# A change to a kernel

A Trainium2 kernel in Tile. Each change is traced through the code before it is run; then its result is given, and at the end why.

## The inputs

From the reference program:

~~~python
D_MODEL = 1024
BATCH = 1
SEQ = 256
DEPTH = 2
GRID_W = 64
CTX_LEN = 256
N_MIXERS = 2
N_A_LAYERS = (DEPTH + 1) // 2
N_B_LAYERS = DEPTH // 2
N_DENSE_LAYERS = (DEPTH + 1) // 2
N_MOE_LAYERS = DEPTH // 2
EPS = 1e-6
NEG_BIG = -1e30
HG_HEADS = 8
HG_DK = 128
HG_DV = D_MODEL // HG_HEADS
HG_FDIM = HG_HEADS * HG_DK
HG_IN_DIM = 3 * HG_FDIM + 2 * D_MODEL
HG_CHUNK = 32
SW_HEADS = 16
SW_KV_HEADS = 4
SW_GROUP = SW_HEADS // SW_KV_HEADS
SW_HEAD_DIM = 64
SW_Q_DIM = SW_HEADS * SW_HEAD_DIM
SW_KV_DIM = SW_KV_HEADS * SW_HEAD_DIM
SW_WINDOW = 128
SW_BLOCK = 128
ROPE_THETA = 10000.0
D_FF = 2816
N_EXPERTS = 8
TOP_K = 2
D_EXPERT = 3584
kernel_name = 'hybrid_hgrn2_swa_moe_diffusion_trunk'
_drawn_inputs = setup_inputs
def setup_inputs(seed: int = 0) -> dict:
    key = jax.random.key(seed)
    ks = jax.random.split(key, 20)
    d = D_MODEL
    nrm = lambda k, shape, s: jax.random.normal(k, shape, jnp.float32) * s
    return {
        'x': nrm(ks[0], (BATCH, SEQ, d), 1.0),
        'c': nrm(ks[1], (BATCH, d), 1.0),
        'ctx': nrm(ks[2], (BATCH, CTX_LEN, d), 1.0),
        'c_ctx': nrm(ks[3], (d,), 1.0),
        'w_mod': nrm(ks[4], (DEPTH, d, 6 * d), 0.5 * d ** -0.5),
        'b_mod': nrm(ks[5], (DEPTH, 6 * d), 0.01),
        'hg_w_in': nrm(ks[6], (N_A_LAYERS, d, HG_IN_DIM), d ** -0.5),
        'hg_lb_logits': nrm(ks[7], (N_A_LAYERS, 2, HG_FDIM), 1.0),
        'hg_norm_w': 1.0 + nrm(ks[8], (N_A_LAYERS, HG_DV), 0.1),
        'hg_w_out': nrm(ks[9], (N_A_LAYERS, d, d), d ** -0.5),
        'sw_w_qkv': nrm(ks[10], (N_B_LAYERS, d, SW_Q_DIM + 2 * SW_KV_DIM), d ** -0.5),
        'sw_q_norm': 1.0 + nrm(ks[11], (N_B_LAYERS, SW_HEAD_DIM), 0.1),
        'sw_k_norm': 1.0 + nrm(ks[12], (N_B_LAYERS, SW_HEAD_DIM), 0.1),
        'sw_sink': nrm(ks[13], (N_B_LAYERS, SW_HEADS), 1.0),
        'sw_w_out': nrm(ks[14], (N_B_LAYERS, SW_Q_DIM, d), SW_Q_DIM ** -0.5),
        'ff_w_gate_up': nrm(ks[15], (N_DENSE_LAYERS, d, 2 * D_FF), d ** -0.5),
        'ff_w_down': nrm(ks[16], (N_DENSE_LAYERS, D_FF, d), D_FF ** -0.5),
        'moe_router': nrm(ks[17], (N_MOE_LAYERS, d, N_EXPERTS), d ** -0.5),
        'moe_w_gate_up': nrm(ks[18], (N_MOE_LAYERS, N_EXPERTS, d, 2 * D_EXPERT), d ** -0.5),
        'moe_w_down': nrm(ks[19], (N_MOE_LAYERS, N_EXPERTS, D_EXPERT, d), D_EXPERT ** -0.5),
    }
def setup_inputs(seed=0):
    import zlib
    import numpy as np
    out = dict(_drawn_inputs(seed))
    spreads = {}
    factors = {'sw_q_norm': 8.0, 'sw_k_norm': 8.0, 'sw_sink': 8.0}
    for name, (base, spread) in spreads.items():
        noise = np.random.default_rng([zlib.crc32(name.encode()), seed]).standard_normal(out[name].shape)
        drawn = base * np.exp(spread * noise) if base else spread * noise
        out[name] = jnp.asarray(drawn.astype(out[name].dtype))
    for name, factor in factors.items():
        out[name] = (out[name] * factor).astype(out[name].dtype)
    return out
~~~

## The kernel

This version passes the check below. Parts that the changes do not touch are left out, as marked.

~~~python
from contextlib import ExitStack
import numpy as np
import concourse.bass as bass
import concourse.tile as tile
from concourse import mybir
F32 = mybir.dt.float32
F32R = mybir.dt.float32r
I32 = mybir.dt.int32
U32 = mybir.dt.uint32
AF = mybir.ActivationFunctionType
ALU = mybir.AluOpType
AX = mybir.AxisListType
PSUM = bass.MemoryType.PSUM
P = 128
D = 1024
KB = D // P
NT = 512
NCTX = 256
EPS = 1e-6
HEADS = 8
LEVELS = (1, 2, 4, 8, 16, 32, 64)
FB = 22
SW_H = 16
NE = 8
DE = 3584
EB = DE // P
EC = DE // 512
BIG = 3.0e38
def view(ap, off, dims):
    return bass.AP(tensor=ap.tensor, offset=ap.offset + off, ap=[list(ap.ap[0])] + [list(d) for d in dims])
class Trunk:
    def __init__(self, tc, ctx, ins, out):
        self.tc, self.nc, self.ins, self.out, self.ctx = tc, tc.nc, ins, out, ctx
        self.const = ctx.enter_context(tc.tile_pool(name="const", bufs=1))
        self.stream = ctx.enter_context(tc.tile_pool(name="stream", bufs=2))
        self.resident = ctx.enter_context(ExitStack())
        self.xp, self.hp, self.work = (self.pool(self.resident, n, "right") for n in ("xp", "hp", "work"))
        self.slots = {"raw": [(self.stream, 3)], "whi": [(self.stream, 2)], "wlo": [(self.stream, 2)]}
        self.turn = {"raw": 0, "whi": 0, "wlo": 0}
    def pool(self, es, name, side=None):
        return es.enter_context(self.tc.tile_pool(name=name, bufs=1, side=side, reuse_waits="tile"))
    def banks(self, es, **tags):
        self.ps = es.enter_context(self.tc.tile_pool(name="ps", bufs=1, space=PSUM, reuse_waits="tile"))
        self.tags = tags
    def bank(self, tag):
        return self.ps.tile([P, NT], F32, name="ps_" + tag, tag=tag, bufs=self.tags[tag])
    def more(self, pool, **bufs):
        for tag, n in bufs.items():
            self.slots[tag].append((pool, n))
            self.turn[tag] = 0
    def slot(self, tag, dtype):
        at = self.turn[tag]
        self.turn[tag] = (at + 1) % sum(n for _, n in self.slots[tag])
        for pool, n in self.slots[tag]:
            if at < n:
                return pool.tile([P, 2048], dtype, name=tag, tag=tag, bufs=n)
            at -= n
    def fewer(self):
        for tag in self.slots:
            self.slots[tag] = self.slots[tag][:1]
            self.turn[tag] = 0
    def raw(self, src, n):
        t = self.slot("raw", F32)
        self.nc.sync.dma_start(t[:, :n], src)
        return t[:, :n]
    def split_into(self, hi, lo, x):
        self.nc.scalar.activation(hi, x, AF.Copy)
        self.nc.vector.tensor_tensor(lo, x, hi.bitcast(F32), op=ALU.subtract)
    def weights(self, src, n):
        r = self.raw(src, n)
        hi, lo = self.slot("whi", F32R), self.slot("wlo", F32R)
        self.split_into(hi[:, :n], lo[:, :n], r)
        return hi[:, :n], lo[:, :n]
    def mm3(self, out, l, r, first, last):
        mm = self.nc.tensor.matmul
        mm(out, l[0], r[0], start=first, stop=False)
        mm(out, l[0], r[1], start=False, stop=False)
        mm(out, l[1], r[0], start=False, stop=last)
    def setup(self):
        nc = self.nc
        c = self.const
        self.ident = c.tile([P, P], F32, name="ident")
        nc.sync.dma_start(self.ident, self.ins["ident"])
        ct = c.tile([P, KB, 2], F32, name="ct")
        nc.sync.dma_start(ct, self.ins["cT"])
        self.x = self.xp.tile([P, KB, NT], F32, name="x")
        for d in range(0, KB, 4):
            nc.sync.dma_start(self.x[:, d:d + 4], self.ins["xT"][:, d:d + 4])
        self.bmod = c.tile([P, 2, 48], F32, name="bmod")
        nc.sync.dma_start(self.bmod, self.ins["bmod"])
        self.ones = c.tile([P, P], F32, name="ones")
        nc.vector.memset(self.ones, 1.0)
        self.cs = c.tile([P, KB, 32], F32, name="cs")
        nc.vector.memset(self.cs, 0.0)
        sg = c.tile([P, KB, 2], F32, name="sg")
        nc.scalar.activation(sg, ct, AF.Sigmoid)
        nc.vector.tensor_tensor(self.cs[:, :, 0:2], ct, sg, op=ALU.mult)
        self.warm = c.tile([P, 2], F32, name="warm")
        nc.vector.memset(self.warm, EPS)
        self.mod = [c.tile([P, 48, 2], F32, name=f"mod{i}") for i in range(2)]
    def modulation(self, cc):
        nc = self.nc
        part = self.bank("a")
        for kh in range(2):
            w = self.raw(self.ins["wmod0"][cc, kh], 2048).rearrange("p (k n) -> p k n", k=4)
            for j in range(4):
                nc.tensor.matmul(part[32 * j:32 * j + 32, :], self.cs[:, kh * 4 + j, :], w[:, j, :],
                                 start=(kh == 0), stop=(kh == 1), tile_position=(0, 32 * j))
        psb = self.work.tile([P, NT], F32, name="psb", tag="w2", bufs=6)
        nc.scalar.copy(psb, part)
        def finish():
            tr = self.bank("a")
            for f in range(4):
                nc.tensor.transpose(tr[:, f * P:(f + 1) * P], psb[:, f * P:(f + 1) * P], self.ident)
            m = self.mod[0][:, cc * 4:cc * 4 + 4, :]
            nc.vector.tensor_reduce(m, tr.rearrange("p (f j m) -> p f m j", f=4, j=4)[:, :, 0:2, :], axis=AX.X, op=ALU.add)
            self.modbias(0, cc * 4, 4)
        return finish
    def modbias(self, layer, f, n):
        m = self.mod[layer][:, f:f + n, :]
        b = self.bmod[:, layer, f:f + n].unsqueeze(2).to_broadcast([P, n, 2])
        self.nc.vector.tensor_tensor(m, m, b, op=ALU.add)
        if f // 8 in (1, 4):
            self.nc.vector.tensor_scalar(m, m, 1.0, None, op0=ALU.add)
    def modulation1(self, c):
        nc = self.nc
        w = self.raw(self.ins["wmod1"][c], 2048).rearrange("p (b k) -> p b k", b=2)
        for b in range(2):
            for who in range(2):
                nc.vector.scalar_tensor_tensor(self.junk, w[:, b], 1.0, self.crow[:, who], op0=ALU.mult, op1=ALU.mult,
                                               accum_out=self.mod[1][:, 2 * c + b, who:who + 1])
        self.modbias(1, 2 * c, 2)
    def mcol(self, layer, part, d, who):
        return self.mod[layer][:, part * 8 + d, who:who + 1]
    def squares(self, d, c0=0):
        nc, w = self.nc, self.work
        n = NT - c0
        sq = w.tile([P, NT], F32, name="sq", tag="w2", bufs=6)
        nc.scalar.activation(sq[:, :n], self.x[:, d, c0:], AF.Square)
        if d == 0:
            self.sqacc = sq
        elif d < KB - 1:
            nc.vector.tensor_tensor(self.sqacc[:, :n], self.sqacc[:, :n], sq[:, :n], op=ALU.add)
        else:
            nc.scalar.activation(self.warm[:, 1:2], self.warm[:, 0:1], AF.Abs_reciprocal_sqrt)
            ssq = self.bank("c")
            nc.tensor.matmul(ssq[:, :n], self.ones, self.sqacc[:, :n], start=True, stop=False)
            nc.tensor.matmul(ssq[:, :n], self.ones, sq[:, :n], start=False, stop=True)
            self.rstd = w.tile([P, NT], F32, name="rstd", tag="w2", bufs=6)
            ms = w.tile([P, NT], F32, name="ms", tag="w2", bufs=6)
            tmp = w.tile([P, NT], F32, name="nt", tag="w2", bufs=6)
            self.rsqrt(self.rstd[:, :n], ssq[:, :n], 1.0 / D, ms[:, :n], tmp[:, :n])
    def rsqrt(self, out, x, scale, ms, tmp):
        nc = self.nc
        nc.scalar.activation(out, x, AF.Abs_reciprocal_sqrt, scale=scale, bias=self.warm[:, 0:1])
        nc.vector.tensor_scalar(ms, x, scale, EPS, op0=ALU.mult, op1=ALU.add)
        nc.vector.tensor_tensor(tmp, out, out, op=ALU.mult)
        nc.vector.scalar_tensor_tensor(tmp, tmp, -0.5, ms, op0=ALU.mult, op1=ALU.mult)
        nc.vector.scalar_tensor_tensor(out, tmp, 1.5, out, op0=ALU.add, op1=ALU.mult)
    def modulated(self, layer, part, c0=0, emit=None):
        nc = self.nc
        n = NT - c0
        if not emit:
            hi = self.hp.tile([P, KB, NT], F32R, name="hhi", tag="hhi")
            lo = self.hp.tile([P, KB, NT], F32R, name="hlo", tag="hlo")
        halves = [(NCTX, NT, 0)] if c0 else [(0, NCTX, 1), (NCTX, NT, 0)]
        for d in range(KB):
            t = self.work.tile([P, NT], F32, name="nrm", tag="w2", bufs=6)
            for a, b, who in halves:
                u = t[:, a - c0:b - c0]
                scale, shift = self.mcol(layer, part + 1, d, who), self.mcol(layer, part, d, who)
                nc.vector.scalar_tensor_tensor(u, self.x[:, d, a:b], scale, self.rstd[:, a - c0:b - c0], op0=ALU.mult, op1=ALU.mult)
                if emit:
                    nc.vector.tensor_scalar(u, u, shift, None, op0=ALU.add)
                else:
                    nc.scalar.activation(hi[:, d, a:b], u, AF.Identity, bias=shift)
                    nc.vector.scalar_tensor_tensor(lo[:, d, a:b], u, shift, hi[:, d, a:b].bitcast(F32), op0=ALU.add, op1=ALU.subtract)
            if emit:
                emit(d, t[:, :n])
        return None if emit else (hi, lo)
    def residual(self, layer, part, d, y, c0=0):
        for a, b, who in ([(NCTX, NT, 0)] if c0 else [(0, NCTX, 1), (NCTX, NT, 0)]):
            self.nc.vector.scalar_tensor_tensor(self.x[:, d, a:b], y[:, a - c0:b - c0], self.mcol(layer, part, d, who),
                                                self.x[:, d, a:b], op0=ALU.mult, op1=ALU.add)
    def hgrn2(self):
        nc, ins = self.nc, self.ins
        with ExitStack() as es:
            self.banks(es, a=5, b=2, c=1)
            done = [self.modulation(cc) for cc in range(4)]
            for f in done:
                f()
            for d in range(KB):
                self.squares(d)
            h = self.modulated(0, 0)
            hw = self.pool(es, "hw")
            masks = hw.tile([P, 5, 32], mybir.dt.uint8, name="masks")
            nc.vector.tensor_copy(masks, self.raw(ins["masks"], 160).rearrange("p (l t) -> p l t", l=5))
            normw = hw.tile([P, P], F32, name="normw")
            nc.sync.dma_start(normw, ins["normw"])
            lg = hw.tile([P, 2, HEADS], F32, name="lg")
            nc.sync.dma_start(lg, ins["lb"])
            ex = hw.tile([P, 2, HEADS], F32, name="lex")
            lb = hw.tile([P, 2, HEADS], F32, name="lbd")
            om = hw.tile([P, 2, HEADS], F32, name="lom")
# ... lines 205 to 208 left out
            nc.vector.tensor_tensor(lb, ex, ex, op=ALU.subtract)
            nc.vector.tensor_scalar(om, lb, -1.0, 1.0, op0=ALU.mult, op1=ALU.add)
            V, G = [None] * 4, [None] * 4
            rT = hw.tile([P, HEADS, NT], F32, name="rT")
            def tok_major(src, c):
                acc = [self.bank("a") for _ in range(2)]
                w = [t.rearrange("p (k n) -> p k n", k=KB) for t in self.weights(src[c], 2048)]
                for i in range(4):
                    for k in range(KB):
                        self.mm3(acc[i // 2][:, i % 2 * 256:i % 2 * 256 + 256], [t[:, k, i * P:(i + 1) * P] for t in h],
                                 [t[:, k, :] for t in w], k == 0, k == KB - 1)
                return acc
            def values(c):
                V[c] = hw.tile([P, 4, 256], F32, name="V", tag="V", bufs=2)
                for i, a in enumerate(tok_major(ins["wv"], c)):
                    nc.scalar.copy(V[c][:, 2 * i:2 * i + 2].rearrange("p a b -> p (a b)"), a)
            def out_gate(c):
                G[c] = hw.tile([P, 4, 256], F32, name="G", tag="G", bufs=2)
                for i, a in enumerate(tok_major(ins["wg"], c)):
                    sg = hw.tile([P, NT], F32, name="gsg", tag="sig", bufs=4)
                    nc.scalar.activation(sg, a, AF.Sigmoid)
                    nc.vector.tensor_tensor(sg, a, sg, op=ALU.mult)
                    nc.gpsimd.tensor_tensor(G[c][:, 2 * i:2 * i + 2].rearrange("p a (h v) -> p (a h) v", h=2),
                                            sg.rearrange("p (h v) -> p h v", h=4),
                                            normw.unsqueeze(1).to_broadcast([P, 4, P]), op=ALU.mult)
            def project(hd):
                acc = [self.bank("a") for _ in range(3)]
                for kh in range(2):
                    w = [t.rearrange("p (k n) -> p k n", k=4) for t in self.weights(ins["whead"][hd, kh], 1536)]
                    for k in range(4):
                        kk = kh * 4 + k
                        for j in range(3):
                            self.mm3(acc[j], [t[:, k, j * P:(j + 1) * P] for t in w], [t[:, kk, :] for t in h], kk == 0, kk == KB - 1)
                return acc
            def gates(hd, acc):
                q = hw.tile([P, NT], F32, name="q", tag="q", bufs=2)
                F = hw.tile([P, 2, NT], F32, name="F", tag="F", bufs=1)
                K = hw.tile([P, 2, NT], F32, name="K", tag="K", bufs=2)
                Q = hw.tile([P, 2, NT], F32, name="Q", tag="Q", bufs=2)
                sg = hw.tile([P, NT], F32, name="qsg", tag="sig", bufs=4)
                nc.scalar.activation(sg, acc[0], AF.Sigmoid)
                nc.vector.tensor_tensor(q, acc[0], sg, op=ALU.mult)
                for dr in range(2):
                    z = acc[1 + dr]
                    nc.scalar.activation(F[:, 1 - dr], z, AF.Sigmoid)
                    kg = hw.tile([P, NT], F32, name="ksg", tag="sig", bufs=4)
                    nc.scalar.activation(kg, z, AF.Sigmoid, scale=-1.0)
                    nc.vector.tensor_scalar(F[:, 1 - dr], F[:, 1 - dr], om[:, dr, hd:hd + 1], lb[:, dr, hd:hd + 1], op0=ALU.mult, op1=ALU.add)
                    for odd in range(2):
                        nc.vector.tensor_scalar(K[:, dr ^ odd, odd::2], kg[:, odd::2], om[:, dr, hd:hd + 1], None, op0=ALU.mult)
                nc.vector.tensor_scalar(F, F, 1e-30, None, op0=ALU.max)
                nc.vector.tensor_tensor(Q, F, q.unsqueeze(1).to_broadcast([P, 2, NT]), op=ALU.mult)
                kk = hw.tile([P, NT], F32, name="kk", tag="sig", bufs=4)
                nc.gpsimd.tensor_tensor(kk, K[:, 0], K[:, 1], op=ALU.add)
                return q, kk, F, K, Q
            def levels(hd, q, kk, T, K, Q):
                S = hw.tile([P, 4, P], F32, name="S", tag="S", bufs=2)
                near = hw.tile([P, 4, 32], F32, name="near", tag="near", bufs=2)
                def blocks(keys, queries, m):
                    sp = self.bank("b")
                    for i in range(4):
                        for j in range(P // m):
                            nc.tensor.matmul(sp[m * j:m * j + m, i * m:(i + 1) * m], keys[:, i * P + m * j:i * P + m * j + m], queries(i, j),
                                             start=True, stop=True, tile_position=(0, m * j))
                    return sp[:, :4 * m].rearrange("p (i t) -> p i t", i=4)
                nc.scalar.copy(near, blocks(kk, lambda i, j: q[:, i * P + 32 * j:i * P + 32 * j + 32], 32))
                A, O = K[:, 0], K[:, 1]
                for li, b in enumerate(LEVELS):
                    L, nb = NT // b, 256 // b
                    if b < 32:
                        sp = blocks(A, lambda i, j: view(Q, i * P + 32 * j, [[2 * b, 16 // b], [NT + b, 2], [1, b]]), 32)
                    else:
                        sp = blocks(A, lambda i, j: Q[:, 1 - j % 2, i * P + b * (j ^ 1):i * P + b * (j ^ 1) + b], b)
                        for j in range(P // b):
                            nc.scalar.copy(S[b * j:b * j + b, :, b * (j ^ 1):b * (j ^ 1) + b], sp[b * j:b * j + b])
                    T2 = hw.tile([P, 2, L // 2], F32, name=f"T{2 * b}", tag=f"T{2 * b}", bufs=1)
                    nc.vector.tensor_tensor(T2, view(T, 0, [[L, 2], [2, nb]]), view(T, 1, [[L, 2], [2, nb]]), op=ALU.mult)
                    A2 = hw.tile([P, NT], F32, name="A", tag="A", bufs=2)
                    if b < 64:
                        h = nb // 2
                        dd = [[4 * b, h], [b, 2], [1, b]]
                        nc.gpsimd.tensor_copy(view(A2, b, dd), view(O, b, dd))
                        nc.vector.tensor_tensor(view(O, b, dd), view(A, b, dd), view(T, 0, [[4, h], [L + 3, 2], [0, b]]), op=ALU.mult)
                        for off, t in ((0, L + 1), (3 * b, 2)):
                            sd = [[4 * b, h], [1, b]]
                            nc.vector.tensor_tensor(view(A2, off, sd), view(A, off, sd), view(T, t, [[4, h], [0, b]]), op=ALU.mult)
                    else:
                        dd = [[P, 4], [1, 64]]
                        nc.gpsimd.tensor_copy(view(A2, 64, dd), view(O, 64, dd))
                        nc.vector.tensor_tensor(view(O, 64, dd), view(A, 64, dd), view(T, 0, [[2, 4], [0, 64]]), op=ALU.mult)
                        nc.vector.tensor_tensor(view(A2, 0, dd), view(A, 0, dd), view(T, L + 1, [[2, 4], [0, 64]]), op=ALU.mult)
                    qc = view(Q, 0, [[2 * b, nb], [NT + b, 2], [1, b]])
                    nc.vector.tensor_tensor(qc, qc, view(T, 1, [[2, nb], [L - 1, 2], [0, b]]), op=ALU.mult)
                    if b < 32:
                        nc.vector.copy_predicated(near, masks[:, li].unsqueeze(1).to_broadcast([P, 4, 32]), sp)
                    if b == 16:
                        for j in range(4):
                            nc.gpsimd.tensor_copy(S[32 * j:32 * j + 32, :, 32 * j:32 * j + 32], near[32 * j:32 * j + 32])
                    A, T = A2, T2
                return S, T, (A, O)
            def states(hd, K, T):
                cols = slice(hd % 2 * P, hd % 2 * P + P)
                st = hw.tile([P, 2, 3, P], F32, name="st", tag="st", bufs=1)
                before = [{}, {}]
                for dr, order in ((0, (0, 1, 2, 3)), (1, (1, 0, 3, 2))):
                    tp = self.bank("c")
                    for j in range(3):
                        i = order[j]
                        nc.tensor.transpose(tp[:, j * P:(j + 1) * P], K[dr][:, i * P:(i + 1) * P], self.ident)
                    kt = hw.tile([P, 3 * P], F32, name="kt", tag="kt", bufs=1)
                    nc.scalar.copy(kt, tp[:, :3 * P])
                    kv = self.bank("c")
                    for j in range(3):
                        nc.tensor.matmul(kv[:, j * P:(j + 1) * P], kt[:, j * P:(j + 1) * P], V[hd // 2][:, order[j], cols], start=True, stop=True)
                    for j in range(3):
                        i = order[j]
                        if j == 0:
                            nc.vector.tensor_copy(st[:, dr, 0], kv[:, :P])
                        else:
                            nc.vector.scalar_tensor_tensor(st[:, dr, j], st[:, dr, j - 1], T[:, 1 - dr, i:i + 1],
                                                           kv[:, j * P:(j + 1) * P], op0=ALU.mult, op1=ALU.add)
                        before[dr][order[j + 1]] = st[:, dr, j]
                return before
            def readout(hd, S, Q, before):
                cols = slice(hd % 2 * P, hd % 2 * P + P)
                v, g = V[hd // 2], G[hd // 2]
                o = self.bank("c")
                for i in range(4):
                    tok = slice(i * P, (i + 1) * P)
                    terms = [(S[:, i], v[:, i, cols])]
                    for dr in range(2):
                        if i in before[dr]:
                            terms.append((Q[:, 1 - dr, tok], before[dr][i]))
                    for n, (l, r) in enumerate(terms):
                        nc.tensor.matmul(o[:, tok], l, r, start=(n == 0), stop=(n == len(terms) - 1))
                ss = hw.tile([P, 4, 4], F32, name="ss", tag="ss", bufs=2)
                sq = hw.tile([P, NT], F32, name="osq", tag="sig", bufs=4)
                for i in range(4):
                    tok = slice(i * P, (i + 1) * P)
                    nc.scalar.activation(sq[:, tok], o[:, tok], AF.Square, accum_out=ss[:, 0, i:i + 1])
                self.rsqrt(ss[:, 1], ss[:, 0], 1.0 / P, ss[:, 2], ss[:, 3])
                tp = self.bank("c")
                for i in range(4):
                    tok = slice(i * P, (i + 1) * P)
                    nc.vector.scalar_tensor_tensor(g[:, i, cols], o[:, tok], ss[:, 1, i:i + 1], g[:, i, cols], op0=ALU.mult, op1=ALU.mult)
                    nc.tensor.transpose(tp[:, tok], g[:, i, cols], self.ident)
                nc.scalar.copy(rT[:, hd], tp)
            done = []
            values(0)
            g = gates(0, project(0))
            acc = project(1)
            for hd in range(HEADS):
                S, T, K = levels(hd, *g)
                Q = g[4]
                if hd % 2 == 0:
                    out_gate(hd // 2)
                if hd < HEADS - 1:
                    g = gates(hd + 1, acc)
                if hd < HEADS - 2:
                    acc = project(hd + 2)
                if hd % 2 and hd < HEADS - 1:
                    values(hd // 2 + 1)
                before = states(hd, K, T)
                for f in done:
                    f()
                done = [self.modulation(cc) for cc in {2: (4,), 3: (5,), 4: (6,), 5: (7,), 6: (8, 9, 10), 7: (11,)}.get(hd, ())]
                readout(hd, S, Q, before)
            for f in done:
                f()
            r = (self.hp.tile([P, KB, NT], F32R, name="rhi", tag="hhi"), self.hp.tile([P, KB, NT], F32R, name="rlo", tag="hlo"))
            for hd in range(HEADS):
                self.split_into(r[0][:, hd], r[1][:, hd], rT[:, hd])
            return r
    def outproj(self, src, r, layer, c0):
        n = NT - c0
        y = [None] * KB
        for cs in ((0, 1), (2,), (3,)):
            ws = [[t.rearrange("p (k n) -> p k n", k=KB) for t in self.weights(src[c], 2048)] for c in cs]
            for ks in (range(KB - 1), (KB - 1,)):
                for c, w in zip(cs, ws):
                    for j in range(2):
                        d = 2 * c + j
                        if ks[0] == 0:
                            y[d] = self.bank("a")[:, :n]
                        for k in ks:
                            self.mm3(y[d], [t[:, k, j * P:(j + 1) * P] for t in w], [t[:, k, :n] for t in r], k == 0, k == KB - 1)
                        if ks[-1] == KB - 1:
                            self.residual(layer, 2, d, y[d], c0)
                            self.squares(d, c0)
    def dense(self, r):
        nc, ins = self.nc, self.ins
        with ExitStack() as es:
            self.banks(es, a=7, c=1)
            fw = self.pool(es, "fw")
            self.more(fw, raw=2)
            self.outproj(ins["hgout"], r, 0, 0)
            h = self.modulated(0, 3)
            self.crow = fw.tile([P, 2, D], F32, name="crow")
            self.junk = fw.tile([P, D], F32, name="junk")
            for who in range(2):
                row = ins["crow"][who]
                nc.sync.dma_start(self.crow[:, who], bass.AP(tensor=row.tensor, offset=row.offset, ap=[[0, P], [1, D]]))
                nc.scalar.activation(self.crow[:, who], self.crow[:, who], AF.Silu)
            groups = [range(0, 8), range(8, 16), range(16, FB)]
            for g, blocks in enumerate(groups):
                acts = []
                for f in blocks:
                    w = [t.rearrange("p (k n) -> p k n", k=KB) for t in self.weights(ins["ffgu"][f], 2048)]
                    gu = [self.bank("a") for _ in range(2)]
                    for k in range(KB):
                        for j in range(2):
                            self.mm3(gu[j], [t[:, k, j * P:(j + 1) * P] for t in w], [t[:, k, :] for t in h], k == 0, k == KB - 1)
                    sg = fw.tile([P, NT], F32, name="sg", tag="sg", bufs=2)
                    nc.scalar.activation(sg, gu[0], AF.Silu)
                    nc.vector.tensor_tensor(sg, gu[1], sg, op=ALU.mult)
                    hi = fw.tile([P, NT], F32R, name="ahi", tag="ahi", bufs=12)
                    lo = fw.tile([P, NT], F32R, name="alo", tag="alo", bufs=12)
                    self.split_into(hi, lo, sg)
                    acts.append((hi, lo))
                    if f > 0:
                        self.modulation1(f - 1)
                nb = len(acts)
                for c in range(4):
                    w = [t.rearrange("p (k n) -> p k n", k=nb) for t in self.weights(ins["ffd"][g, c][:, :nb * 256], nb * 256)]
                    if g == 1 and c < 3:
                        self.modulation1(FB - 1 + c)
                    for j in range(2):
                        d = 2 * c + j
                        y = self.bank("a")
                        for k in range(nb):
                            self.mm3(y, [t[:, k, j * P:(j + 1) * P] for t in w], acts[k], k == 0, k == nb - 1)
                        self.residual(0, 5, d, y)
                        if g == len(groups) - 1:
                            self.squares(d)
            self.fewer()
    def attention(self):
        nc, ins = self.nc, self.ins
        with ExitStack() as es:
            self.banks(es, a=4, t=2, c=2)
            h = self.modulated(1, 0)
            aw = self.pool(es, "aw")
            self.more(aw, raw=3)
            cst = aw.tile([P, 4, 256], F32, name="cst")
            nc.sync.dma_start(cst, ins["attc"])
# ... lines 453 to 455 left out
            vec = aw.tile([P, 20], F32, name="vec")
            nc.sync.dma_start(vec, ins["attv"])
            qnw, knw, sink = vec[:, 0:1], vec[:, 1:2], vec[:, 4:20]
            nsink = aw.tile([P, 16], F32, name="nsink")
            nc.vector.tensor_scalar(nsink, sink, -1.0, None, op0=ALU.mult)
            def normed(ps, out, w, lat):
                n = NT
                raw = aw.tile([P, NT], F32, name="qkraw", tag="qkraw", bufs=2)
                sq = aw.tile([P, NT], F32, name="qksq", tag="qksq", bufs=2)
                for i, p in enumerate(ps):
                    m = n // len(ps)
                    nc.scalar.copy(raw[:, i * m:(i + 1) * m], p)
                    nc.scalar.activation(sq[:, i * m:(i + 1) * m], p, AF.Square)
                ss = self.bank("c")
                nc.tensor.matmul(ss, bd, sq, start=True, stop=True)
                rs = aw.tile([P, NT], F32, name="qkrs", tag="qkrs", bufs=2)
                ms = aw.tile([P, NT], F32, name="qkms", tag="qkms", bufs=2)
# ... lines 473 to 484 left out
            K = aw.tile([P, 2, NT], F32, name="K")
            V = aw.tile([P, 4, 256], F32, name="V")
            Q = aw.tile([P, KB, 256], F32, name="Q")
# ... lines 488 to 506 left out
            oh = self.hp.tile([P, KB, NT], F32R, name="ohi", tag="hhi")
            ol = self.hp.tile([P, KB, NT], F32R, name="olo", tag="hlo")
            def scores(j, i):
                out = []
                for half in range(2):
# ... lines 512 to 517 left out
                    st = aw.tile([P, 8], F32, name="st", tag="st", bufs=6)
# ... lines 519 to 521 left out
                    p = aw.tile([P, NT], F32, name="p", tag="p", bufs=5)
# ... lines 523 to 529 left out
            def turned(ps):
                out = []
                for half, p in enumerate(ps):
                    tp = self.bank("t")
                    for t in range(4):
                        nc.tensor.transpose(tp[:, t * P:(t + 1) * P], p[:, t * P:(t + 1) * P], self.ident)
                    pt = aw.tile([P, NT], F32, name="pt", tag="pt", bufs=4)
                    nc.scalar.copy(pt, tp)
                    out.append(pt)
                return out
            ob = [None]
            def values(j, i, pts):
                if i == 0:
                    ob[0] = self.bank("c")
                for t in range(4):
                    for half in range(2):
                        kv = 2 * (j // 4) + half
                        nc.tensor.matmul(ob[0][64 * half:64 * half + 64, i * P:(i + 1) * P], V[:, t, kv * 64:(kv + 1) * 64],
                                         pts[half][:, t * P:(t + 1) * P], start=(t == 0), stop=(t == 3), tile_position=(0, 64 * half))
                if i == 1:
                    self.split_into(oh[:, j, :256], ol[:, j, :256], ob[0][:, :256])
            units = [(j, i) for j in range(KB) for i in range(2)]
            soft, turn = {}, {}
            for n in range(len(units) + 2):
                if n < len(units):
                    soft[n] = scores(*units[n])
                if 0 < n <= len(units):
                    turn[n - 1] = turned(soft.pop(n - 1))
                if n > 1:
                    values(*units[n - 2], turn.pop(n - 2))
            self.fewer()
            return oh, ol
    def experts(self, o):
        nc, tc, ins = self.nc, self.tc, self.ins
        with ExitStack() as es:
            self.banks(es, a=5, b=2, c=1)
            ew = self.pool(es, "ew")
            self.more(ew, raw=1)
            self.outproj(ins["swout"], o, 1, NCTX)
            cst = ew.tile([P, 3, P], F32, name="moec")
            nc.sync.dma_start(cst, ins["moec"])
            tri, iota, lt = cst[:, 0], cst[:, 1], cst[:, 2, :64].rearrange("p (a b) -> p a b", a=8)
            rt = ew.tile([P, KB, NE], F32, name="rt")
            nc.sync.dma_start(rt, ins["router"])
            th = ew.tile([P, 2, D], F32R, name="th")
            tl = ew.tile([P, 2, D], F32R, name="tl")
            acc = ew.tile([P, 2, D], F32, name="acc")
            lg = [self.bank("b"), self.bank("b")]
            def emit(d, t):
                tp = self.bank("a")
                for i in range(2):
                    nc.tensor.matmul(lg[i][:, :NE], t[:, i * P:(i + 1) * P], rt[:, d], start=(d == 0), stop=(d == KB - 1))
                    nc.tensor.transpose(tp[:, i * P:(i + 1) * P], t[:, i * P:(i + 1) * P], self.ident)
                    nc.tensor.transpose(tp[:, (2 + i) * P:(3 + i) * P], self.x[:, d, NCTX + i * P:NCTX + (i + 1) * P], self.ident)
                cols = slice(d * P, (d + 1) * P)
                h2 = tp[:, :256].rearrange("p (i n) -> p i n", i=2)
                nc.scalar.activation(th[:, :, cols], h2, AF.Copy)
                nc.vector.tensor_tensor(tl[:, :, cols], h2, th[:, :, cols].bitcast(F32), op=ALU.subtract)
                nc.scalar.copy(acc[:, :, cols], tp[:, 256:].rearrange("p (i n) -> p i n", i=2))
            self.modulated(1, 3, NCTX, emit)
            gf = ew.tile([P, D], F32, name="gf")
            for c in range(2):
                dg = self.work.tile([P, NT], F32, name="dg", tag="w2", bufs=6)
# ... lines 593 to 597 left out
            logit = ew.tile([P, 2, NE], F32, name="logit")
# ... lines 599 to 602 left out
            cmp = ew.tile(sh, F32, name="cmp")
            eq = ew.tile(sh, F32, name="eq")
            rank = ew.tile([P, 2, NE], F32, name="rank")
# ... lines 606 to 610 left out
            sel = ew.tile([P, 3, 2, NE], F32, name="sel")
# ... lines 612 to 614 left out
            top = ew.tile([P, 4, 2], F32, name="top")
            pick = ew.tile([P, 2, NE], F32, name="pick")
# ... lines 617 to 619 left out
            mx = ew.tile([P, 2], F32, name="mx")
# ... lines 621 to 626 left out
            gate = ew.tile([P, 2, NE], F32, name="gate")
# ... lines 628 to 637 left out
            slot = ew.tile([P, 2, 2, NE], F32, name="slot")
# ... lines 639 to 641 left out
            most = ew.tile([P, 2], F32, name="most")
            nc.vector.reduce_max(most[:, 0:1], pp[:, 2 * NE:3 * NE], axis=AX.X)
            mosti = ew.tile([P, 1], I32, name="mosti")
# ... lines 645 to 647 left out
            def gather(e, over):
                hot = ew.tile([P, 2, P], F32R, name="hot", tag="hot", bufs=2)
                for i in range(2):
                    nc.vector.tensor_scalar(hot[:, i], iota, slot[:, over, i, e:e + 1], None, op0=ALU.is_equal)
                xe = [ew.tile([P, KB, P], F32R, name="xe" + n, tag="xe" + n, bufs=2) for n in "hl"]
# ... lines 653 to 663 left out
                hotT = ew.tile([P, 2 * P], F32R, name="hotT", tag="hotT", bufs=2)
                nc.scalar.activation(hotT, tp[:, :2 * P], AF.Copy)
                return xe, hotT
            def up(e, c, xe):
# ... lines 668 to 674 left out
                sg = ew.tile([P, NT], F32, name="esg", tag="esg", bufs=2)
# ... lines 676 to 680 left out
                hi = ew.tile([P, NT], F32R, name="eahi", tag="eahi", bufs=2)
                lo = ew.tile([P, NT], F32R, name="ealo", tag="ealo", bufs=2)
                self.split_into(hi, lo, t)
                return hi, lo
            def down(e, c, act, y):
                for q in range(2):
                    w = [t.rearrange("p (k n) -> p k n", k=2) for t in self.weights(ins["moed"][e, c, q], 2048)]
                    for k in range(2):
                        f = 2 * q + k
                        for n in range(2):
                            self.mm3(y[n], [t[:, f * P:(f + 1) * P] for t in act], [t[:, k, n * NT:(n + 1) * NT] for t in w],
                                     c == 0 and f == 0, c == EC - 1 and f == 3)
            def scatter(e, hotT, y):
                for n in range(2):
                    cols = slice(n * NT, (n + 1) * NT)
                    yg = ew.tile([P, NT], F32, name="yg", tag="yg", bufs=2)
                    nc.vector.tensor_tensor(yg, y[n], gf[:, cols], op=ALU.mult)
                    hi = ew.tile([P, NT], F32R, name="yhi", tag="yhi", bufs=2)
                    lo = ew.tile([P, NT], F32R, name="ylo", tag="ylo", bufs=2)
# ... lines 700 to 705 left out
            def run(over):
                work = [(e, c) for e in range(NE) for c in range(EC)]
                ready, left, y = gather(0, over), None, None
                for e, c in work + [(NE, 0)]:
# ... lines 710 to 719 left out
                    if e < NE:
                        left = (e, c, act, now[1])
                        if c == EC - 3 and e < NE - 1:
                            ready = gather(e + 1, over)
                for i in range(2):
                    nc.sync.dma_start(self.out[0, i * P:(i + 1) * P, :], acc[:, i])
            run(0)
            n = nc.values_load(mosti[0:1, 0:1], min_val=0, max_val=2 * P)
            with tc.If(n > P):
                run(1)
    def run(self):
        self.setup()
        r = self.hgrn2()
        self.dense(r)
        o = self.attention()
        self.experts(o)
def layout(inp):
    f = lambda n: np.asarray(inp[n], np.float32) if np.asarray(inp[n]).dtype == np.float32 else np.asarray(inp[n])
    ca = np.ascontiguousarray
    a = {}
    x, cx = f("x")[0], f("ctx")[0]
    a["xT"] = ca(np.concatenate([cx, x], 0).T.reshape(KB, P, NT).transpose(1, 0, 2))
    a["cT"] = ca(np.stack([f("c")[0], f("c_ctx")], 1).reshape(KB, P, 2).transpose(1, 0, 2))
    a["wmod0"] = ca(f("w_mod")[0].reshape(2, 4, P, 12, 512).transpose(3, 0, 2, 1, 4)).reshape(12, 2, P, 2048)
    a["wmod1"] = ca(f("w_mod")[1].reshape(D, 24, 2, P).transpose(1, 3, 2, 0)).reshape(24, P, 2048)
    a["crow"] = ca(np.stack([f("c")[0], f("c_ctx")]))
    a["bmod"] = ca(f("b_mod").reshape(2, 48, P).transpose(2, 0, 1))
    wi = f("hg_w_in")[0].reshape(2, 4, P, 5, D)
    hd = wi[:, :, :, [0, 2, 3]].reshape(2, 4, P, 3, HEADS, P)
    a["whead"] = ca(hd.transpose(4, 0, 2, 1, 3, 5)).reshape(HEADS, 2, P, 1536)
    for n, j in (("wv", 1), ("wg", 4)):
        a[n] = ca(wi[:, :, :, j].reshape(KB, P, 4, 256).transpose(2, 1, 0, 3)).reshape(4, P, 2048)
    a["lb"] = ca(f("hg_lb_logits")[0].reshape(2, HEADS, P).transpose(2, 0, 1))
    a["normw"] = ca(np.broadcast_to(f("hg_norm_w")[0], (P, P)))
    a["hgout"] = ca(f("hg_w_out")[0].reshape(KB, P, 4, 256).transpose(2, 1, 0, 3)).reshape(4, P, 2048)
    a["ident"] = np.eye(P, dtype=np.float32)
    s = np.arange(P)
    t = np.arange(32)
    m = [(s[:, None] % 32 // (2 * b) == t[None] // (2 * b)) & (s[:, None] % 32 // b != t[None] // b) for b in LEVELS[:5]]
    a["masks"] = ca(np.stack(m, 1).astype(np.float32)).reshape(P, 160)
    gu = f("ff_w_gate_up")[0].reshape(KB, P, 2, FB, P)
    a["ffgu"] = ca(gu.transpose(3, 1, 0, 2, 4)).reshape(FB, P, 2048)
    dn = np.zeros((24, P, D), np.float32)
    dn[:FB] = f("ff_w_down")[0].reshape(FB, P, D)
    a["ffd"] = ca(dn.reshape(3, 8, P, 4, 256).transpose(0, 3, 2, 1, 4)).reshape(3, 4, P, 2048)
    heads = np.array([[2 * (j // 4) * 4 + j % 4, (2 * (j // 4) + 1) * 4 + j % 4] for j in range(KB)])
    wq = f("sw_w_qkv")[0]
    q = wq[:, :D].reshape(D, SW_H, 64)[:, heads.ravel()].reshape(KB, P, 4, 256)
    a["swq"] = ca(q.transpose(2, 1, 0, 3)).reshape(4, P, 2048)
    a["swk"] = ca(wq[:, D:D + 256].reshape(KB, P, 256).transpose(1, 0, 2)).reshape(P, 2048)
    a["swv"] = ca(wq[:, D + 256:].reshape(KB, P, 256).transpose(1, 0, 2)).reshape(P, 2048)
# ... lines 771 to 773 left out
    vec[:, 0] = np.tile(f("sw_q_norm")[0], 2)
    vec[:, 1] = np.tile(f("sw_k_norm")[0], 2)
# ... lines 776 to 781 left out
    ang = np.tile(np.concatenate([row, row, col, col], 1), (1, 2)).T
# ... lines 783 to 802 left out
def kernel(**inputs):
    import concourse.bacc as bacc
    from concourse.bass_utils import run_bass_kernel_spmd
    nc = bacc.Bacc("TRN2", target_bir_lowering=False, num_devices=1)
    arrays = layout(inputs)
    ins = {n: nc.dram_tensor(n, a.shape, mybir.dt.from_np(a.dtype), kind="ExternalInput").ap() for n, a in arrays.items()}
    out = nc.dram_tensor("out", (1, 256, D), F32, kind="ExternalOutput").ap()
    with tile.TileContext(nc) as tc, ExitStack() as ctx:
        Trunk(tc, ctx, ins, out).run()
    r = run_bass_kernel_spmd(nc, [arrays], core_ids=[0])
    return r.results[0]["out"]
~~~

## The check

Each version is built for the chip and then run in the instruction-level simulator with its race detector on. The run must end, and the outputs must be finite and agree with the reference within bounds. A version can fail by a data race, a semaphore race, a deadlock, NaN or inf, wrong values, a read of memory that it has not written, or a refusal by the build. The simulator fills memory that was never written with NaN and refuses most reads of bytes that still belong to an earlier tile. Tile gives a tile its slot at its first write; tiles of one tag take their slots in the order in which the code first writes them, while other ready work may be reordered; a deadlock over slots is found when the kernel is built.

## Change 1, to the kernel above

~~~diff
--- before.py
+++ after.py
@@ -26,6 +26,8 @@
 EB = DE // P
 EC = DE // 512
 BIG = 3.0e38
+PE_MOD1 = (4, 5, 10, 11)
+DVE_MOD1 = tuple(c for c in range(24) if c // 2 not in PE_MOD1)
 def view(ap, off, dims):
     return bass.AP(tensor=ap.tensor, offset=ap.offset + off, ap=[list(ap.ap[0])] + [list(d) for d in dims])
 class Trunk:
@@ -98,11 +100,11 @@
         self.warm = c.tile([P, 2], F32, name="warm")
         nc.vector.memset(self.warm, EPS)
         self.mod = [c.tile([P, 48, 2], F32, name=f"mod{i}") for i in range(2)]
-    def modulation(self, cc):
+    def modulation(self, layer, cc):
         nc = self.nc
         part = self.bank("a")
         for kh in range(2):
-            w = self.raw(self.ins["wmod0"][cc, kh], 2048).rearrange("p (k n) -> p k n", k=4)
+            w = self.raw(self.ins["wmod0"][cc, kh] if layer == 0 else self.ins["wmod1"][PE_MOD1.index(cc), kh], 2048).rearrange("p (k n) -> p k n", k=4)
             for j in range(4):
                 nc.tensor.matmul(part[32 * j:32 * j + 32, :], self.cs[:, kh * 4 + j, :], w[:, j, :],
                                  start=(kh == 0), stop=(kh == 1), tile_position=(0, 32 * j))
@@ -112,9 +114,9 @@
             tr = self.bank("a")
             for f in range(4):
                 nc.tensor.transpose(tr[:, f * P:(f + 1) * P], psb[:, f * P:(f + 1) * P], self.ident)
-            m = self.mod[0][:, cc * 4:cc * 4 + 4, :]
+            m = self.mod[layer][:, cc * 4:cc * 4 + 4, :]
             nc.vector.tensor_reduce(m, tr.rearrange("p (f j m) -> p f m j", f=4, j=4)[:, :, 0:2, :], axis=AX.X, op=ALU.add)
-            self.modbias(0, cc * 4, 4)
+            self.modbias(layer, cc * 4, 4)
         return finish
     def modbias(self, layer, f, n):
         m = self.mod[layer][:, f:f + n, :]
@@ -122,9 +124,10 @@
         self.nc.vector.tensor_tensor(m, m, b, op=ALU.add)
         if f // 8 in (1, 4):
             self.nc.vector.tensor_scalar(m, m, 1.0, None, op0=ALU.add)
-    def modulation1(self, c):
+    def modulation1(self, n):
         nc = self.nc
-        w = self.raw(self.ins["wmod1"][c], 2048).rearrange("p (b k) -> p b k", b=2)
+        c = DVE_MOD1[n]
+        w = self.raw(self.ins["wmod1t"][n], 2048).rearrange("p (b k) -> p b k", b=2)
         for b in range(2):
             for who in range(2):
                 nc.vector.scalar_tensor_tensor(self.junk, w[:, b], 1.0, self.crow[:, who], op0=ALU.mult, op1=ALU.mult,
@@ -136,16 +139,17 @@
         nc, w = self.nc, self.work
         n = NT - c0
         sq = w.tile([P, NT], F32, name="sq", tag="w2", bufs=6)
-        nc.scalar.activation(sq[:, :n], self.x[:, d, c0:], AF.Square)
         if d == 0:
             self.sqacc = sq
-        elif d < KB - 1:
-            nc.vector.tensor_tensor(self.sqacc[:, :n], self.sqacc[:, :n], sq[:, :n], op=ALU.add)
-        else:
+        if d == KB - 1:
             nc.scalar.activation(self.warm[:, 1:2], self.warm[:, 0:1], AF.Abs_reciprocal_sqrt)
+        for a, b in ([(c0, NT)] if c0 or d < KB - 1 else [(0, NCTX), (NCTX, NT)]):
+            nc.scalar.activation(sq[:, a - c0:b - c0], self.x[:, d, a:b], AF.Square)
+            if d:
+                nc.vector.tensor_tensor(self.sqacc[:, a - c0:b - c0], self.sqacc[:, a - c0:b - c0], sq[:, a - c0:b - c0], op=ALU.add)
+        if d == KB - 1:
             ssq = self.bank("c")
-            nc.tensor.matmul(ssq[:, :n], self.ones, self.sqacc[:, :n], start=True, stop=False)
-            nc.tensor.matmul(ssq[:, :n], self.ones, sq[:, :n], start=False, stop=True)
+            nc.tensor.matmul(ssq[:, :n], self.ones, self.sqacc[:, :n], start=True, stop=True)
             self.rstd = w.tile([P, NT], F32, name="rstd", tag="w2", bufs=6)
             ms = w.tile([P, NT], F32, name="ms", tag="w2", bufs=6)
             tmp = w.tile([P, NT], F32, name="nt", tag="w2", bufs=6)
@@ -157,14 +161,16 @@
         nc.vector.tensor_tensor(tmp, out, out, op=ALU.mult)
         nc.vector.scalar_tensor_tensor(tmp, tmp, -0.5, ms, op0=ALU.mult, op1=ALU.mult)
         nc.vector.scalar_tensor_tensor(out, tmp, 1.5, out, op0=ALU.add, op1=ALU.mult)
-    def modulated(self, layer, part, c0=0, emit=None):
+    def modulated(self, layer, part, c0=0, emit=None, blocks=range(KB), h=None):
         nc = self.nc
         n = NT - c0
-        if not emit:
+        if h:
+            hi, lo = h
+        elif not emit:
             hi = self.hp.tile([P, KB, NT], F32R, name="hhi", tag="hhi")
             lo = self.hp.tile([P, KB, NT], F32R, name="hlo", tag="hlo")
         halves = [(NCTX, NT, 0)] if c0 else [(0, NCTX, 1), (NCTX, NT, 0)]
-        for d in range(KB):
+        for d in blocks:
             t = self.work.tile([P, NT], F32, name="nrm", tag="w2", bufs=6)
             for a, b, who in halves:
                 u = t[:, a - c0:b - c0]
@@ -186,12 +192,12 @@
         nc, ins = self.nc, self.ins
         with ExitStack() as es:
             self.banks(es, a=5, b=2, c=1)
-            done = [self.modulation(cc) for cc in range(4)]
+            for d in range(KB):
+                self.squares(d)
+            done = [self.modulation(0, cc) for cc in (0, 2)]
             for f in done:
                 f()
-            for d in range(KB):
-                self.squares(d)
-            h = self.modulated(0, 0)
+            h = self.modulated(0, 0, blocks=range(4))
             hw = self.pool(es, "hw")
             masks = hw.tile([P, 5, 32], mybir.dt.uint8, name="masks")
             nc.vector.tensor_copy(masks, self.raw(ins["masks"], 160).rearrange("p (l t) -> p l t", l=5))
@@ -218,6 +224,25 @@
                         self.mm3(acc[i // 2][:, i % 2 * 256:i % 2 * 256 + 256], [t[:, k, i * P:(i + 1) * P] for t in h],
                                  [t[:, k, :] for t in w], k == 0, k == KB - 1)
                 return acc
+            def begin():
+                va = [self.bank(t) for t in "aabb"]
+                V[0] = hw.tile([P, 4, 256], F32, name="V", tag="V", bufs=2)
+                acc = [self.bank("a") for _ in range(3)]
+                for kh in range(2):
+                    wv = [t.rearrange("p (k n) -> p k n", k=4) for t in self.weights(ins["wv"][0][:, kh * 1024:(kh + 1) * 1024], 1024)]
+                    if kh:
+                        self.modulated(0, 0, blocks=range(4, KB), h=h)
+                    for i in range(4):
+                        for k in range(4):
+                            kk = kh * 4 + k
+                            self.mm3(va[i][:, :256], [t[:, kk, i * P:(i + 1) * P] for t in h], [t[:, k, :] for t in wv], kk == 0, kk == KB - 1)
+                    project(0, (kh,), acc)
+                    if not kh:
+                        for f in [self.modulation(0, cc) for cc in (1, 3)]:
+                            f()
+                for i in range(4):
+                    nc.scalar.copy(V[0][:, i], va[i][:, :256])
+                return acc
             def values(c):
                 V[c] = hw.tile([P, 4, 256], F32, name="V", tag="V", bufs=2)
                 for i, a in enumerate(tok_major(ins["wv"], c)):
@@ -231,9 +256,9 @@
                     nc.gpsimd.tensor_tensor(G[c][:, 2 * i:2 * i + 2].rearrange("p a (h v) -> p (a h) v", h=2),
                                             sg.rearrange("p (h v) -> p h v", h=4),
                                             normw.unsqueeze(1).to_broadcast([P, 4, P]), op=ALU.mult)
-            def project(hd):
-                acc = [self.bank("a") for _ in range(3)]
-                for kh in range(2):
+            def project(hd, khs=(0, 1), acc=None):
+                acc = acc or [self.bank("a") for _ in range(3)]
+                for kh in khs:
                     w = [t.rearrange("p (k n) -> p k n", k=4) for t in self.weights(ins["whead"][hd, kh], 1536)]
                     for k in range(4):
                         kk = kh * 4 + k
@@ -354,8 +379,7 @@
                     nc.tensor.transpose(tp[:, tok], g[:, i, cols], self.ident)
                 nc.scalar.copy(rT[:, hd], tp)
             done = []
-            values(0)
-            g = gates(0, project(0))
+            g = gates(0, begin())
             acc = project(1)
             for hd in range(HEADS):
                 S, T, K = levels(hd, *g)
@@ -371,7 +395,7 @@
                 before = states(hd, K, T)
                 for f in done:
                     f()
-                done = [self.modulation(cc) for cc in {2: (4,), 3: (5,), 4: (6,), 5: (7,), 6: (8, 9, 10), 7: (11,)}.get(hd, ())]
+                done = [self.modulation(0, 4 + hd)] if hd < 6 else []
                 readout(hd, S, Q, before)
             for f in done:
                 f()
@@ -402,6 +426,8 @@
             fw = self.pool(es, "fw")
             self.more(fw, raw=2)
             self.outproj(ins["hgout"], r, 0, 0)
+            for f in [self.modulation(0, cc) for cc in (10, 11)]:
+                f()
             h = self.modulated(0, 3)
             self.crow = fw.tile([P, 2, D], F32, name="crow")
             self.junk = fw.tile([P, D], F32, name="junk")
@@ -425,13 +451,11 @@
                     lo = fw.tile([P, NT], F32R, name="alo", tag="alo", bufs=12)
                     self.split_into(hi, lo, sg)
                     acts.append((hi, lo))
-                    if f > 0:
+                    if 0 < f <= len(DVE_MOD1):
                         self.modulation1(f - 1)
                 nb = len(acts)
                 for c in range(4):
                     w = [t.rearrange("p (k n) -> p k n", k=nb) for t in self.weights(ins["ffd"][g, c][:, :nb * 256], nb * 256)]
-                    if g == 1 and c < 3:
-                        self.modulation1(FB - 1 + c)
                     for j in range(2):
                         d = 2 * c + j
                         y = self.bank("a")
@@ -445,6 +469,8 @@
         nc, ins = self.nc, self.ins
         with ExitStack() as es:
             self.banks(es, a=4, t=2, c=2)
+            for f in [self.modulation(1, cc) for cc in (4, 5)]:
+                f()
             h = self.modulated(1, 0)
             aw = self.pool(es, "aw")
             self.more(aw, raw=3)
@@ -566,6 +592,8 @@
             ew = self.pool(es, "ew")
             self.more(ew, raw=1)
             self.outproj(ins["swout"], o, 1, NCTX)
+            for f in [self.modulation(1, cc) for cc in (10, 11)]:
+                f()
             cst = ew.tile([P, 3, P], F32, name="moec")
             nc.sync.dma_start(cst, ins["moec"])
             tri, iota, lt = cst[:, 0], cst[:, 1], cst[:, 2, :64].rearrange("p (a b) -> p a b", a=8)
@@ -741,7 +769,8 @@
     a["xT"] = ca(np.concatenate([cx, x], 0).T.reshape(KB, P, NT).transpose(1, 0, 2))
     a["cT"] = ca(np.stack([f("c")[0], f("c_ctx")], 1).reshape(KB, P, 2).transpose(1, 0, 2))
     a["wmod0"] = ca(f("w_mod")[0].reshape(2, 4, P, 12, 512).transpose(3, 0, 2, 1, 4)).reshape(12, 2, P, 2048)
-    a["wmod1"] = ca(f("w_mod")[1].reshape(D, 24, 2, P).transpose(1, 3, 2, 0)).reshape(24, P, 2048)
+    a["wmod1"] = ca(f("w_mod")[1].reshape(2, 4, P, 12, 512)[:, :, :, PE_MOD1].transpose(3, 0, 2, 1, 4)).reshape(4, 2, P, 2048)
+    a["wmod1t"] = ca(f("w_mod")[1].reshape(D, 24, 2, P)[:, DVE_MOD1].transpose(1, 3, 2, 0)).reshape(16, P, 2048)
     a["crow"] = ca(np.stack([f("c")[0], f("c_ctx")]))
     a["bmod"] = ca(f("b_mod").reshape(2, 48, P).transpose(2, 0, 1))
     wi = f("hg_w_in")[0].reshape(2, 4, P, 5, D)
~~~

### Trace

1. The diff, hunk by hunk.
   - Constants: `PE_MOD1`, `DVE_MOD1`.
   - `modulation(layer, cc)`: source is `wmod0[cc, kh]` or `wmod1[PE_MOD1.index(cc), kh]`, result goes to `mod[layer]`. It takes two PSUM tiles of tag `a` (`part`, `tr`) and one `w2` tile.
   - `modulation1(n)`: column pair `DVE_MOD1[n]`, source `wmod1t[n]`.
   - `squares`: the last block is also added into `sqacc`, and one ones-matmul replaces two.
   - `modulated`: `blocks` and `h` arguments, so `hhi`/`hlo` can be filled in two calls.
   - `hgrn2` head: squares first, modulation 0 and 2, then blocks 0 to 3.
   - New `begin()`: four `va` banks (tags a, a, b, b), three `acc` banks (tag a), halves of `wv[0]`, modulation 1 and 3 in the middle, blocks 4 to 7.
   - `project`: optional `khs` and `acc`.
   - Head loop: one modulation for each `hd < 6`.
   - `dense`, `attention`, `experts`: modulations 10/11, layer-1 4/5, layer-1 10/11.
   - `layout`: `wmod1` as `(4, 2, P, 2048)`, `wmod1t` as `(16, P, 2048)`.

2. Constants and layout. `c // 2` runs over 0 to 11, and removing 4, 5, 10, 11 drops 8 of 24 values, so `DVE_MOD1` has 16 entries, as the reshape to 16 expects. The other array has axes (2, 4, P, 4, 512) after selection, and the transpose gives (4, 2, P, 4, 512), which flattens to 2048. For `cc`, columns `cc*4` to `cc*4+3` are the pairs `2cc` and `2cc+1`, so the two sets partition all 48 columns. The sizes and the indices agree.

3. Does every `mod` column exist before it is read? Layer 0: the first `modulated(0, 0, blocks=range(4))` reads columns 0-3 and 8-11. Modulation 0 writes 0-3 and modulation 2 writes 8-11. Blocks 4 to 7 read 4-7 and 12-15, from modulations 1 and 3. Heads 0 to 5 issue cc 4 to 9, that is columns 16-39, enough for part 2 in `outproj` and parts 3 and 4 in `modulated(0, 3)`. Then cc 10 and 11 give part 5. Layer 1: `0 < f <= 16` gives n = 0 to 15, covering parts 0, 1, 3, 4. cc 4, 5 are part 2, before the experts' `outproj`. cc 10, 11 are part 5, traced after it. All columns have a writer traced before their reader.

4. `squares`. At d = 0, `if d:` skips the add and `sqacc` is the square. For d = 1 to 6 the range is whole. At d = 7 with c0 = 0 the ranges are 0:256 and 256:512, and with c0 = 256 one range maps to 0:256. Every term is summed once. The single matmul has start and stop both true, over `[:, :n]`, 512 fp32 at most, which is one 2 KiB bank. This closes.

5. `w2` has six buffers, and `rstd` now lives until blocks 4 to 7. Could that exhaust the tag? During that time `psb` (two at once) and `nrm` tiles come and go, each freed by its own readers. The old code kept `rstd` across eight `nrm` tiles with six slots, so a long-lived tile does not stop the others. One held slot leaves five, and `psb` needs two.

6. PSUM tag counts in `hgrn2`: `self.banks(es, a=5, b=2, c=1)`, eight banks in all. The early modulations 0 and 2 write two `part` and later two `tr` tiles of tag `a`. Their readers are the `psb` copy and the `tensor_reduce`, neither of which needs anything from `begin()`. All four can be freed.

7. Now `begin()` in order of first writes.
   - `va = [self.bank(t) for t in "aabb"]`: va[0], va[1] are tag a, and va[2], va[3] are tag b.
   - `acc = [self.bank("a") for _ in range(3)]`: three more of tag a.
   - kh = 0: the `mm3(va[i][:, :256], ...)` loop for i = 0 to 3, k = 0 to 3, first writes va[0] to va[3]. Tag a now holds 2 of 5, tag b 2 of 2.
   - `project(0, (kh,), acc)` receives a non-empty list, so `acc or [...]` allocates nothing. Its matmuls first write acc[0] to acc[2]. Tag a now holds 5 of 5.
   - `for f in [self.modulation(0, cc) for cc in (1, 3)]`: `part = self.bank("a")` for cc = 1, whose first write is `nc.tensor.matmul(part[32 * j:...])`. This is a sixth live tile of tag a.

8. Can any of the five slots be free at that point? va[0] and va[1] are still open groups: `kk == KB - 1` stops them only at kh = 1, k = 3, and their reader is `nc.scalar.copy(V[0][:, i], va[i][:, :256])` after the loop. acc[0] to acc[2] likewise end at kh = 1 and are read in `gates(0, begin())`. None is released before kh = 1 has run.

9. Might the scheduler run kh = 1 before the modulation, since it may reorder ready work? The kh = 1 matmuls read `h[..][:, kk]` for kk = 4 to 7. Those blocks are written by `self.modulated(0, 0, blocks=range(4, KB), h=h)`, whose scale and shift are `mcol(0, 1, d, who)` and `mcol(0, 0, d, who)` with d = 4 to 7, columns 12-15 and 4-7. These come only from the `tensor_reduce` over `tr` in the `finish` of modulations 3 and 1. Each `tr` is a transpose of a `psb`, copied from `part`, which needs a tag-a slot. So the chain is closed: `part` waits for a release of a tag-a tile; that waits for the kh = 1 matmuls; those wait for blocks 4 to 7; those wait for `mod[0]`; that waits for `part`. Every link is a data dependency or a slot, and reordering cannot open it.

10. Could the modulation take a slot before `acc`? Tiles of one tag are first written in code order, and `part` comes after all of va[0], va[1], acc[0], acc[1], acc[2]. Tags b and c have other slots and are not interchangeable with a. Even if it could, the `tr` tiles would need slots too. The cycle stands.

11. Remaining places, briefly. In the head loop the modulation tiles are traced after `project(hd + 2)` has taken three a banks, leaving two; `part` is freed by its `psb` copy, so that use is fine. The dense (a=7), attention (a=4) and experts (a=5) calls sit where no long group holds tag a. Operand kinds are those of existing calls.

12. Weighing. The column coverage, the layout and the squares close. The PSUM count in `begin()` does not: five tag-a banks are held while modulation 1 needs a sixth, and their release depends on that modulation. It is certain on every schedule and arises before any value could be compared. The forecast is a deadlock over slots, found while the kernel is built.

Verdict before the run: it deadlocks (chance of passing: 3 in 100).

### Result

The version deadlocked.

~~~text
DeadlockException: Deadlock detected!
Tile ps_a_329 (needed by I-332, InstMatmult from kernel.py::109) is waiting for a slot of tag 'a' of pool 'ps' (bufs=5); all of that tag's slots are held by ps_a_225, ps_a_226, ps_a_230, ps_a_231, ps_a_232.
Tile raw_351 (needed by I-352, InstDMACopy from kernel.py::66) is waiting for a slot of tag 'raw' (without tag= or offset=, a tile's tag is its name) of pool 'stream' (bufs=3); all of that tag's slots are held by raw_330, raw_336, raw_345.
If the tiles on a line above must be live at the same time, raise bufs= for their tag or give some of them another tag.
  line 839, in kernel: with tile.TileContext(nc) as tc, ExitStack() as ctx:
~~~

## Trying a fix

Steps 7 to 9 hold: ps_a_329 is the sixth tile, held out by ps_a_225, 226, 230, 231, 232. raw_351 waits behind the stalled modulation's raws. The mid-`begin()` modulations need a bank outside tag `a`; tag `c`'s single bank is idle there, so eight banks suffice.

~~~diff
--- before.py
+++ after.py
@@ -101,7 +101,7 @@
         nc.vector.memset(self.warm, EPS)
         self.mod = [c.tile([P, 48, 2], F32, name=f"mod{i}") for i in range(2)]
-    def modulation(self, layer, cc):
+    def modulation(self, layer, cc, tag="a"):
         nc = self.nc
-        part = self.bank("a")
+        part = self.bank(tag)
         for kh in range(2):
             w = self.raw(self.ins["wmod0"][cc, kh] if layer == 0 else self.ins["wmod1"][PE_MOD1.index(cc), kh], 2048).rearrange("p (k n) -> p k n", k=4)
@@ -112,5 +112,5 @@
         nc.scalar.copy(psb, part)
         def finish():
-            tr = self.bank("a")
+            tr = self.bank(tag)
             for f in range(4):
                 nc.tensor.transpose(tr[:, f * P:(f + 1) * P], psb[:, f * P:(f + 1) * P], self.ident)
@@ -239,5 +239,5 @@
                     project(0, (kh,), acc)
                     if not kh:
-                        for f in [self.modulation(0, cc) for cc in (1, 3)]:
+                        for f in [self.modulation(0, cc, "c") for cc in (1, 3)]:
                             f()
                 for i in range(4):
~~~

Tag `c` holds only `ssq`, freed once `rsqrt` has read it. Both `part` tiles and both `tr` tiles then pass through its one slot in turn, each freed by its copy or reduce, before `states` uses it. No pool grows. `rstd`, two `psb` and the `nrm` tiles fit six `w2` slots. The new risk is that serial chain; a second fault in the later modulations could have been hidden, but their counts close. Chance of passing: 88 in 100.

The patched version passed the check.

It was not run on a chip. The run confirms that the slot cycle is gone, and the serial chain through one `c` slot built as forecast. The patch cures the fault. The middle modulations' `part` and `tr` tiles now take turns in one bank. Issuing modulations 1 and 3 before the groups open would also break the cycle, but would drop their placement mid-`begin()`. No hunk was tested alone.

## Why change 1 failed

A tile waits while all slots of its tag are held, and a wait that the holders' release depends on never ends. The message states the wait; the check's description adds that tiles of one tag are first written in code order. Before the change, all four early modulations stood in the code before `values(0)` and `project(0)`, so they took their tag `a` banks first, and none of them stood between two halves of an open accumulation.

On a chip. The build stops while the instructions are being ordered, so no program exists and nothing reaches a chip.

The trace in hindsight. The forecast was right. Step 7 decided it by its count and step 9 by closing the cycle. One wording is false, in step 9: "These come only from the `tensor_reduce`". `finish` also calls `self.modbias(layer, cc * 4, 4)`, which writes the same columns; the cycle is unchanged. The trace does not reach the raw line of the message, a consequence of the same stall. The reshapes of step 2 had already run, since `kernel` calls `layout` before it builds. The failing build leaves the column indices of step 2 and the closures in steps 3 to 5 unsettled; the patched version, which keeps those lines, supports them.

To carry over. When a helper that takes a tile is moved to a point where other tiles of its tag are live, such as between two halves of an open accumulation, count the live tiles of that tag against its slots, and check whether the release of the held ones depends on the helper's result.
